# A change to a kernel

A Trainium2 kernel in Tile. Each change is traced through the code before it is run; then its result is given, and at the end why.

## The inputs

From the reference program:

~~~python
D_MODEL = 1024
BATCH = 1
SEQ = 512
DEPTH = 2
GRID_W = 64
CTX_LEN = 256
D_FF = 4 * D_MODEL
N_MOD = 6
MLA_HEADS = 8
QK_NOPE = 64
QK_ROPE = 32
QK_DIM = QK_NOPE + QK_ROPE
V_DIM = 64
MLA_WIDTH = MLA_HEADS * V_DIM
Q_LORA = 256
KV_LORA = 128
AXIS_DIM = QK_ROPE // 2
ROPE_THETA = 10000.0
Q_BLOCK = 128
SM_SCALE = 1.0 / math.sqrt(QK_DIM)
CONF_WIDTH = 256
CONF_K = 31
SC_WIDTH = 256
SC_K = 3
MIX_WIDTH = MLA_WIDTH + CONF_WIDTH + SC_WIDTH
Q_END = Q_LORA
KV_START = Q_END
KV_END = KV_START + KV_LORA
ROPE_END = KV_END + QK_ROPE
CONF_END = ROPE_END + 2 * CONF_WIDTH
IN_WIDTH = CONF_END + 3 * SC_WIDTH
EPS = 1e-6
DEPTH_2 = 1
HEAD_DIM = 64
ROPE_DIMS = HEAD_DIM // 4
ROPE_THETA_2 = 500000.0
NORM_EPS = 1e-6
NEG_INF = -1e30
NSA_HEADS = 8
NSA_KV_GROUPS = 2
NSA_Q_PER_KV = NSA_HEADS // NSA_KV_GROUPS
CMP_BLOCK = 32
CMP_STRIDE = 16
CMP_HIDDEN = 256
SLC_BLOCK = 64
SLC_TOPN = 16
FORCE_SCORE = 1e3
WIN = 512
NSA_QBLOCK = 64
DIL_PATTERNS = ((128, 1), (512, 4), (2048, 16))
def setup_inputs(seed=0):
    out = dict(first_inputs(seed))
    for name, value in second_inputs(seed + 1).items():
        if name != "x":
            out[name + "_2"] = value
    return out
def setup_inputs(seed=0):
    import zlib
    import numpy as np
    out = dict(_drawn_inputs(seed))
    spreads = {}
    factors = {'g_q': 4.124,
     'conf_dw_b': 3.534,
     'conf_ln_b': 4.733,
     'norm1_g_2': 4.546,
     'nsa_q_norm_2': 8.0,
     'nsa_k_norm_2': 8.0,
     'cmp_pe_k_2': 6.522,
     'dil_q_norm_2': 8.0,
     'dil_k_norm_2': 8.0,
     'cmp_pe_v_2': 6.922,
     'norm2_g_2': 8.0}
    for name, (base, spread) in spreads.items():
        noise = np.random.default_rng([zlib.crc32(name.encode()), seed]).standard_normal(out[name].shape)
        drawn = base * np.exp(spread * noise) if base else spread * noise
        out[name] = __import__('jax').numpy.asarray(drawn.astype(out[name].dtype))
    for name, factor in factors.items():
        out[name] = (out[name] * factor).astype(out[name].dtype)
    return out
~~~

## The kernel

This version passes the check below. Parts that the changes do not touch are left out, as marked.

~~~python
import numpy as np
import concourse.bass as bass
import concourse.tile as tile
from concourse import mybir
F32 = mybir.dt.float32
F32R = mybir.dt.float32r
BF16 = mybir.dt.bfloat16
I32 = mybir.dt.int32
AF = mybir.ActivationFunctionType
OP = mybir.AluOpType
AX = mybir.AxisListType
PSUM = bass.MemoryType.PSUM
D, S, SC, T = 1024, 512, 256, 768
NK = 8
EPS = 1e-6
# ... lines 16 to 21 left out
VOFF = {}
# ... lines 23 to 26 left out
        _o += _c
for _n, _c in (("c", 16), ("norm1_g_2", 8), ("norm2_g_2", 8), ("hn", 10), ("pe", 32)):
    VOFF[_n] = (_o, _c)
    _o += _c
NV = _o
# ... lines 32 to 38 stand in the diff
NWH = 3
NG2 = 32
GATE_AT = {"p": 1, ("c", 0): 1, ("c", 2): 1} | {("n",) + x: 1 for x in ((0, 1), (0, 3), (1, 2), (2, 0), (2, 3), (3, 2))} | {("d", jp, qb): 1 for jp in range(2) for qb in range(4) if jp + qb < 4}
NGA = 6
PQ_AT = (10, 10, 11, 12, 13)
# ... lines 44 to 62 left out
CN_P = (2, 3)
# ... lines 64 to 66 left out
AN_P = (3, 5)
# ... lines 68 to 76 left out
NTB = S // TBW
# ... lines 78 to 88 left out
def axial_tables():
    f = np.float32
    row = np.repeat(np.arange(8), 64).astype(f)
    col = np.tile(np.arange(64), 8).astype(f)
    inv = (1.0 / (f(10000.0) ** (np.arange(0, 16, 2, dtype=f) / f(16)))).astype(f)
    ar, ac = row[:, None] * inv, col[:, None] * inv
# ... lines 95 to 98 left out
    c[:, SC:] = np.cos(ang).T
    s[:, SC:] = (np.sin(ang) * sgn).T
    tq = np.concatenate([np.ones((64, T), f), c, s], 0)
    tk = np.concatenate([c, s, np.zeros((64, T), f)], 0)
    return tq, tk
def pack(inp):
    i = {k: np.asarray(v) for k, v in inp.items()}
    o = {}
    o["xT"] = i["x"][0].T.reshape(8, 128, S)
    o["cT"] = i["ctx"][0].T.reshape(8, 128, SC)
# ... lines 109 to 120 left out
    vec.append(np.tile(np.concatenate(hn, 0).T, (2, 1)))
# ... lines 122 to 149 left out
    tq, tk = axial_tables()
# ... lines 151 to 173 left out
def pack2(i, o):
# ... lines 175 to 209 left out
    c, s = rope2_tables(np.arange(S))
# ... lines 211 to 231 left out
class K:
    def __init__(self, tc, a, out):
        self.tc, self.nc, self.a, self.out = tc, tc.nc, a, out
        self.es = __import__("contextlib").ExitStack()
        self.cp = self.es.enter_context(tc.tile_pool(name="cp", bufs=1))
        self.ps = self.es.enter_context(tc.tile_pool(name="ps", bufs=4, space=PSUM))
# ... lines 238 to 243 stand in the diff
        self.n += 1
        return f"{s}_{self.n}"
    def acc(self):
        return self.ps.tile([128, 1024], F32, tag="a", name=self.nm("a"), bufs=2)
    def acc1(self):
        return self.ps.tile([128, 512], F32, tag="b", name=self.nm("b"), bufs=4)
    def t(self, tag, shape, dt=F32, bufs=None, pool=None):
        if pool is None and 512 < shape[-1] <= T + 4:
            return self.sp.tile([128, T + 4], dt, tag="g", name=self.nm(tag), bufs=NG)[:, :shape[-1]]
        return (pool or self.sp).tile(shape, dt, tag=tag, name=self.nm(tag), bufs=bufs)
    def split(self, raw, shape):
        nc = self.nc
        hi = self.t("wh", shape, F32R, NWH, self.wp)
        lo = self.t("wl", shape, F32R, NWH, self.wp)
        nc.scalar.copy(hi, raw)
        nc.vector.tensor_tensor(lo, raw, hi, op=OP.subtract)
        return hi, lo
    def wunit(self, ap, shape=(128, 8, 128)):
        raw = self.t("raw", list(shape), F32, NRAW, self.wp)
        self.nc.sync.dma_start(out=raw, in_=ap)
        return self.split(raw, list(shape))
    def take(self, key, hold=False):
        if not self.ready:
            self.ready.append((self.plan[0][0], self.plan.popleft()[1]()))
        k, w = self.ready.popleft()
        assert k == key, (k, key)
        self.held += hold
        while self.plan and len(self.ready) + self.held + (not hold) < NWH:
            self.ready.append((self.plan[0][0], self.plan.popleft()[1]()))
# ... lines 273 to 289 left out
    def ct(self, tag, w):
        return self.t("PTq", [128, 512], F32, 6)[:, :w]
    def rstd(self, mean_ps, n, t=None):
        nc = self.nc
        v, y = (t(x, n) if t else self.t(x, [128, T])[:, :n] for x in ("rs_v", "rs_y"))
        nc.scalar.activation(y, mean_ps, AF.Abs_reciprocal_sqrt, bias=self.eps)
        nc.scalar.activation(v, y, AF.Square)
        nc.vector.scalar_tensor_tensor(v, mean_ps, EPS, v, op0=OP.add, op1=OP.mult)
        nc.vector.scalar_tensor_tensor(y, v, 3.0, y, op0=OP.subtract, op1=OP.mult)
        return y
# ... lines 300 to 302 left out
    def cols_rstd(self, p, n):
        nc = self.nc
        m = n // 128
        x, y, h, u = (self.t("rc", [128, 8], bufs=16)[:, :m] for _ in range(4))
        nc.vector.tensor_scalar(x, p[:, :m], EPS, None, op0=OP.add)
        nc.vector.tensor_scalar(y.bitcast(I32), x.bitcast(I32), -0.5, 1597463007.0, op0=OP.mult, op1=OP.add)
        nc.vector.tensor_tensor(h, y, y, op=OP.mult)
        nc.vector.tensor_tensor(h, h, x, op=OP.mult)
        nc.vector.scalar_tensor_tensor(y, h, 3.0, y, op0=OP.subtract, op1=OP.mult)
        nc.vector.scalar_tensor_tensor(h, y, CUB[0] / 4, y, op0=OP.mult, op1=OP.mult)
        nc.vector.tensor_tensor(h, h, x, op=OP.mult)
        nc.vector.scalar_tensor_tensor(u, h, CUB[1], h, op0=OP.subtract, op1=OP.mult)
# ... lines 315 to 344 left out
    def sumsq_add(self, acc, c, n, dst=None):
# ... lines 346 to 350 left out
        nc.vector.tensor_tensor(acc, acc, s, op=OP.add)
        return acc
    def setup(self):
# ... lines 354 to 372 left out
        self.eps = cp.tile([128, 1], F32, name="eps")
        nc.gpsimd.memset(self.eps, EPS)
        self.load_xc()
        self.x = [cp.tile([128, S], F32, name=f"x{k}") for k in range(8)]
        for k in range(8):
            nc.sync.dma_start(out=self.x[k][:, :256], in_=a["xT"][k, :, :256])
        o, _ = VOFF["c"]
# ... lines 380 to 382 left out
    def load_xc(self):
        self.xc = []
        for i in range(0, 8, 3):
            t = self.t("xc", [128, T])
            for k in range(i, min(i + 3, 8)):
                c = t[:, (k - i) * SC:(k - i) * SC + SC]
                self.nc.sync.dma_start(out=c, in_=self.a["cT"][k])
                self.xc.append(c)
    def xa(self, k, c0, c1):
        return self.xc[k][:, c0:c1] if c1 <= SC else self.x[k][:, c0 - SC:c1 - SC]
    def pipe(self, tasks):
        live, now = [], 0
        end = object()
        def go(g):
            n = next(g, end)
            if n is not end:
                live.append((now + n, g))
        for t in tasks:
# ... lines 401 to 405 left out
            for _, x in due:
                go(x)
        while live:
            now = min(d for d, _ in live)
            due, live[:] = [x for x in live if x[0] <= now], [x for x in live if x[0] > now]
            for _, x in due:
# ... lines 412 to 416 left out
                return
            n -= 1
    def g(self, l, name):
        o, c = VOFF[(l, name)] if l is not None else VOFF[name]
        return self.vecn[:, o:o + c]
# ... lines 422 to 433 stand in the diff
        return r
    def mod_group(self, l, g, ws):
        nc = self.nc
        p = self.acc1()
# ... lines 438 to 444 stand in the diff
            nc.tensor.transpose(q[:, c * 128:c * 128 + 128], row[:, c * 128:c * 128 + 128], self.eye)
        m = self.mod[l][:, 2 * g:2 * g + 2, :]
        nc.vector.tensor_reduce(m, q.rearrange("p (c j r) -> p c r j", c=2, j=4)[:, :, 0:2, :], axis=AX.X, op=OP.add)
        b = self.v(l, "b_mod")[:, 2 * g:2 * g + 2]
        nc.vector.tensor_tensor(m, m, b[:, :, None].to_broadcast([128, 2, 2]), op=OP.add)
    def mods(self, todo):
        def step(i):
            ws = self.mw or self.mod_load(*todo[i])
            self.mod_group(*todo[i], ws)
            self.mw = self.mod_load(*todo[i + 1]) if i + 1 < len(todo) else None
        return [lambda i=i: step(i) for i in range(len(todo))]
    def tick(self, upto=1000):
        if self.fq and self.nfq < upto:
            self.nfq += 1
            self.fq.popleft()()
    def mod_fold(self, l, j, gname, plus_one, k0, k1):
        r = self.cp.tile([128, k1 - k0, 2], F32, name=self.nm("mf"))
        g = self.g(l, gname)[:, k0:k1, None].to_broadcast([128, k1 - k0, 2])
        m = self.mod[l][:, 8 * j + k0:8 * j + k1, :]
        if plus_one:
            self.nc.vector.scalar_tensor_tensor(r, m, 1.0, g, op0=OP.add, op1=OP.mult)
# ... lines 466 to 468 left out
    def fold(self, l, j, gname, plus_one, k):
        key = l, j, k // 2
        if key not in self.folds:
            self.folds[key] = self.mod_fold(l, j, gname, plus_one, k // 2 * 2, k // 2 * 2 + 2)
        return self.folds[key][:, k % 2]
    def hbuf(self):
        return (self.t("hh", [128, T], F32R), self.t("hl", [128, T], F32R))
    def pieces(self, r):
        return [(s, max(r[0], a), min(r[1], b)) for s, a, b in ((1, 0, SC), (0, SC, T)) if r[0] < b and r[1] > a]
    def prenorm(self, l, j, gname, mean, hs, rg):
        nc = self.nc
        x0, x1 = rg
        if RT_M:
            y = self.cols_rstd(mean, x1 - x0)
            yield
            r = self.spread(mean, y, x1 - x0, self.ct if KEEP else None)
        else:
            r = self.rstd(mean, x1 - x0, self.ct)
        sh = self.mod[l][:, 8 * j:8 * j + 8, :]
        for k in range(8):
            gs = self.fold(l, j + 1, gname, True, k)
            t = self.ct("pn_t", x1 - x0)
            for s, a, b in self.pieces(rg):
                hi, lo = hs[k][0][:, a:b], hs[k][1][:, a:b]
                u = t[:, a - x0:b - x0]
                nc.vector.scalar_tensor_tensor(u, self.xa(k, a, b), gs[:, s:s + 1], r[:, a - x0:b - x0], op0=OP.mult, op1=OP.mult)
                nc.scalar.activation(hi, u, AF.Identity, bias=sh[:, k, s:s + 1])
                nc.vector.scalar_tensor_tensor(lo, u, sh[:, k, s:s + 1], hi, op0=OP.add, op1=OP.subtract)
            yield
    def chain(self, l, j, gname, Y, ssq, nxt, hs, rg):
        nc = self.nc
        x0, x1 = rg
        w = x1 - x0
        r = yield from self.rstd_of(ssq, w, 1024, RT_C, self.ct, KEEP)
        mean = None
        for k in range(8):
            t = self.ct("pn_t", w)
            mg = self.fold(l, j, gname, False, k)
            nc.vector.tensor_tensor(t, Y[k][:, x0:x1], r, op=OP.mult)
            for s, a, b in self.pieces(rg):
                x = self.xa(k, a, b)
                nc.vector.scalar_tensor_tensor(x, t[:, a - x0:b - x0], mg[:, s:s + 1], x, op0=OP.mult, op1=OP.add)
            mean = self.meansq_x(mean, k, rg, nxt)
            yield
# ... lines 513 to 519 stand in the diff
        w = x1 - x0
        s = self.ct("sqt", w)
        for _, a, b in self.pieces(rg):
            nc.scalar.activation(s[:, a - x0:b - x0], self.xa(k, a, b), AF.Square)
        if k == 0:
# ... lines 525 to 530 left out
    def lin(self, ap, hs, R, w=None, ks=None):
# ... lines 532 to 545 left out
        for p, (x0, x1) in zip(self.lin(None, hs, R, self.take(u[0])), R):
            u[1](p, x0, x1)
    def stagger(self, units, hs, stages, n, upto):
        ws = []
        for i, u in enumerate(units):
            ws.append(self.take(u[0], i + 1 < len(units)))
        for i, stage in enumerate(stages):
            for j, rg in stage:
                units[j][1](self.lin(None, hs, [rg], ws[j])[0], *rg)
# ... lines 555 to 559 left out
    def start(self, units, hs):
        rg = ALL[0]
# ... lines 562 to 564 left out
        ps = [p[:, :512], p[:, 512:], self.acc()[:, :512]]
        for i in range(4):
# ... lines 567 to 570 left out
            else:
                mean = None
                for k in range(8):
                    mean = self.meansq_x(mean, k, ALL[1])
                self.bg.append(self.prenorm(0, 0, "g_pre_mix", mean, hs, ALL[1]))
# ... lines 576 to 580 left out
        for u, p in zip(units, ps):
            u[1](p, *rg)
# ... lines 583 to 585 left out
    def to_hilo(self, src, n, dst=None):
        hi, lo = dst or (self.t("hi", [128, T], F32R)[:, :n], self.t("lo", [128, T], F32R)[:, :n])
        self.nc.scalar.copy(hi, src)
        self.nc.vector.tensor_tensor(lo, src, hi, op=OP.subtract)
        return hi, lo
# ... lines 591 to 594 left out
    def layer(self, l, hs):
        nc, a = self.nc, self.a
        last = l == 1
        RS = LAT if last else ALL
        R = [(SC, T)] if last else ALL
        c0 = R[0][0]
        n = T - c0
        C = slice(c0, T)
        streams = [p for rg in R for p in ([(0, SC, T)] if last else [(1, 0, SC), (0, SC, T)])][:1 if last else 2]
        gb = self.g(l, "g_branch")
        ms = [None] * 8
        U, CV, sgs = [], [], {}
        wc = self.g(l, "conf_dw_w")
        bc = self.v(l, "conf_dw_b")
        def conf_g(j):
# ... lines 610 to 616 stand in the diff
            CV.append(self.t("cv", [128, T]))
            sg = sgs.pop(j)
            def out(p, x0, x1):
                for s, b, e in self.pieces((x0, x1)):
                    o = 15 if s else 45
                    nc.vector.scalar_tensor_tensor(u[:, b + o:e + o], sg[:, b:e], 1.0, p[:, b - x0:e - x0], op0=OP.add, op1=OP.mult)
            return ("win", l, 5 + 2 * j), out
        todo = [(tap, j) for j in range(2) for tap in range(31)]
        def conv(m):
            for tap, j in todo[:m]:
                wt = wc[:, j * 31 + tap:j * 31 + tap + 1]
                for s, x0, x1 in streams:
                    o0 = tap + (0 if s else 30)
                    src = U[j][:, x0 + o0:x1 + o0]
                    if tap == 0:
                        nc.vector.tensor_scalar(CV[j][:, x0:x1], src, wt, bc[:, j:j + 1], op0=OP.mult, op1=OP.add)
                    else:
                        nc.vector.scalar_tensor_tensor(CV[j][:, x0:x1], src, wt, CV[j][:, x0:x1], op0=OP.mult, op1=OP.add)
            del todo[:m]
        def conf_norm():
            conv(62)
            for x0, x1 in R:
# ... lines 639 to 642 left out
                for j in range(2):
                    nc.vector.tensor_tensor(CV[j][:, x0:x1], CV[j][:, x0:x1], p, op=OP.subtract)
            sq = self.sumsq([c[:, C] for c in CV], n)
            yield CN_Y
            r = yield from self.rstd_of(sq, n, 256, RT_L, wait=RW_L)
            yield CN_Z
            for j in range(2):
                nc.vector.tensor_tensor(CV[j][:, C], CV[j][:, C], r, op=OP.mult)
                nc.scalar.activation(CV[j][:, C], CV[j][:, C], AF.Silu, scale=self.g(l, "conf_ln_g")[:, j:j + 1],
                                     bias=self.v(l, "conf_ln_b")[:, j:j + 1])
            yield CN_Z
            sq = self.sumsq([c[:, C] for c in CV], n)
            yield CN_Y
            yield from branch_norm(CV, sq, 4)
        def branch_norm(src, sq, k0):
            r = yield from self.rstd_of(sq, n, 256, RT_L, wait=RW_L)
# ... lines 659 to 662 left out
        SCV = []
        ws = self.v(l, "sc_dw_w")
        def sc_c(j):
            cg = sgs[j] = self.t("sg", [128, T])
            self.unit((("win", l, 8 + 3 * j), lambda p, x0, x1: nc.scalar.copy(cg[:, x0:x1], p)), hs, R)
            conv(NCONV)
        def sc_h(j):
            cg = sgs.pop(j)
            u = self.t("su", [128, T + 4])
            for e in (slice(0, 1), slice(SC + 1, SC + 3), slice(T + 3, T + 4)):
# ... lines 673 to 679 left out
            for tap in range(3):
                wt = ws[:, j * 3 + tap:j * 3 + tap + 1]
                for s, x0, x1 in streams:
# ... lines 683 to 686 left out
                    else:
                        nc.vector.scalar_tensor_tensor(cv[:, x0:x1], src, wt, cv[:, x0:x1], op0=OP.mult, op1=OP.add)
            SCV.append(cv)
# ... lines 690 to 694 left out
        def sc_norm():
            sq = self.sumsq([c[:, C] for c in SCV], n)
            yield 2
            yield from branch_norm(SCV, sq, 6)
        ckv, qh, KT, QT, V = [], [], [], {}, []
        kv = {}
        def kv_u():
            z = kv["z"] = self.t("zkv", [128, T])
            return ("win", l, 0), lambda p, x0, x1: nc.scalar.copy(z[:, x0:x1], p)
        def kr_u():
            tk = self.t("tk", [128, T])
            self.late = lambda: nc.gpsimd.dma_start(out=tk, in_=a["tk"])
            if last:
# ... lines 708 to 710 left out
        def kv_norm():
            sq = self.sumsq_add(None, kv["z"], T)
            yield 1
            r = yield from self.rstd_of(sq, T, 128, RT_L, wait=RW_L)
            ckv.extend(self.normed_hilo(kv["z"], r, self.g(l, "g_kv"), T))
        def kr_rows():
            kr = self.to_hilo(kv["r"], T)
            yield 1
            for i in range(4):
                KT.append((self.t("kh", [128, T], F32R), self.t("kl", [128, T], F32R)))
            for x0, x1 in ALL:
# ... lines 722 to 724 left out
                h, lo = KT[0]
                nc.scalar.copy(h[64:128, x0:x1], p[64:128])
                nc.vector.tensor_tensor(lo[64:128, x0:x1], p[64:128], h[64:128, x0:x1], op=OP.subtract)
            for i in range(1, 4):
                for e in range(2):
                    (nc.vector.tensor_copy if e else nc.scalar.copy)(KT[i][e][64:128, :], KT[0][e][64:128, :])
        zq = []
        def q_unit(j):
            z = self.t("zq", [128, T])
            self.unit((("win", l, 2 + j), lambda p, x0, x1: nc.scalar.copy(z[:, x0:x1], p)), hs, R)
            zq.append(z[:, C])
            conv(NCONV)
            if j == 1:
                sq = self.sumsq(zq, n)
                yield 1
                r = yield from self.rstd_of(sq, n, 256, RT_L, wait=RW_L)
                gq = self.g(l, "g_q")
                for i in range(2):
                    b = self.hbuf()
                    self.normed_hilo(zq[i], r, gq[:, i:i + 1], n, [x[:, C] for x in b])
                    qh.append(b)
# ... lines 746 to 755 stand in the diff
            self.mm3([p], (ckv[0][:, cs], ckv[1][:, cs]), [wt["v"]], True, True)
            for i in range(4):
                (nc.vector.tensor_copy if i % 2 else nc.scalar.copy)(V[i][:, c, :], p[:, i * 128:i * 128 + 128])
        def k_head(h):
            kh, kl = KT[h % 4]
# ... lines 761 to 765 left out
            for x0, x1 in ALL:
                p = self.acc1()[:, :x1 - x0]
                self.mm3([p], (w[0][:, h, :], w[1][:, h, :]), [(ckv[0][:, x0:x1], ckv[1][:, x0:x1])], True, True)
                nc.scalar.copy(kh[0:64, x0:x1], p[0:64])
                nc.vector.tensor_tensor(kl[0:64, x0:x1], p[0:64], kh[0:64, x0:x1], op=OP.subtract)
        def q_head(h):
# ... lines 772 to 775 left out
            for x0, x1 in R:
# ... lines 777 to 780 left out
                nc.vector.tensor_tensor(t[:, x0:x1], p, self.tq[:, x0:x1], op=OP.mult)
# ... lines 782 to 786 left out
        def att(i, c):
            nk = SC if c < 2 else T
# ... lines 789 to 796 left out
            for e in range(2):
                h = 2 * i + e
                segs = [(0, SC)] if c < 2 else ALL
# ... lines 800 to 802 left out
                nc.vector.reduce_max(mx[:, 0:1], ps[e], axis=AX.X)
                nc.vector.tensor_scalar(mx[:, 1:2], mx[:, 0:1], -SM, None, op0=OP.mult)
                P = self.t("P", [128, T])[:, :nk]
                nc.scalar.activation(P, ps[e], AF.Exp, bias=mx[:, 1:2], scale=SM, accum_out=mx[:, 2:3])
                nc.vector.reciprocal(mx[:, 3:4], mx[:, 2:3])
                nc.vector.tensor_scalar(P, P, mx[:, 3:4], None, op0=OP.mult)
                Ps.append(P)
# ... lines 810 to 812 left out
            for b0 in range(0, len(blocks), 4):
# ... lines 814 to 816 left out
                dst = self.t("PTq", [128, 512], bufs=6)
                nc.scalar.copy(dst, p)
# ... lines 819 to 823 left out
            for e in range(2):
                pr = slice(64 * e, 64 * e + 64)
                for kc in range(nkb):
                    nc.tensor.matmul(o[pr, c % 2 * 128:c % 2 * 128 + 128], V[i][:, kc, pr], PT[e * nkb + kc],
                                     start=kc == 0, stop=kc == nkb - 1, tile_position=(0, 64 * e))
            if c % 2:
                if i not in ATT:
                    ATT[i] = self.t("att", [128, T])
                nc.scalar.copy(ATT[i][:, c * 128 - 128:c * 128 + 128], po.pop((i, c // 2)))
            for rg in RS:
                if c * 128 + 128 == rg[1]:
                    sqa[rg] = self.sumsq_add(sqa.get(rg), ATT[i][:, rg[0]:rg[1]], rg[1] - rg[0])
        def att_norm(rg):
            x0, x1 = rg
            r = yield from self.rstd_of(sqa[rg], x1 - x0, 512, RT_A, wait=RW_A)
# ... lines 839 to 844 left out
        Y, sq = [], {}
        def wo_unit(i, k):
            rg = RS[i]
            x0, x1 = rg
            if i == 0:
                Y.append(self.t("y", [128, T]))
            p = self.lin(None, ms, [rg], self.take(("wo", l, i, k)), [4, 5, 6, 7, 0, 1, 2, 3])
            nc.scalar.copy(Y[k][:, x0:x1], p[0])
            sq[rg] = self.sumsq_add(sq.get(rg), Y[k][:, x0:x1], x1 - x0)
        def post(rg):
            self.bg.append(self.chain(l, 2, "g_post_mix", Y, sq[rg], (l, 3, "g_pre_mlp"), ms, rg))
        L = lambda f, *x: lambda: f(*x)
# ... lines 857 to 859 left out
        def nop():
            pass
        if last:
# ... lines 863 to 872 left out
        side = {(0, 3): sc_norm, CN_P: conf_norm, AN_P: L(att_norm, RS[0])}
        for i in range(4):
            proj = [L(f, 2 * i + 2 + e) for e in range(2) for f in (k_head, q_head)] if i < 3 else [nop] * 4
            for c in range(2, 6) if last else range(6):
                tasks += [L(att, i, c), proj[c - 2] if c > 1 else nop, L(conv, NCA), side.get((i, c), tick)]
# ... lines 878 to 884 left out
        if not last:
# ... lines 886 to 889 left out
            wo_unit(1, k)
            self.adv(2)
        for _ in range(TK_P):
            self.tick(40)
        self.adv()
# ... lines 895 to 901 stand in the diff
            def out(p, x0, x1):
                t = self.t("pn_t", [128, T])
                nc.vector.tensor_scalar(t[:, x0:x1], p, 0.0, None, op0=OP.max)
                nc.vector.tensor_tensor(t[:, x0:x1], t[:, x0:x1], p, op=OP.mult)
                self.to_hilo(t[:, x0:x1], x1 - x0, [h[:, x0:x1] for h in hl])
# ... lines 907 to 912 stand in the diff
                self.stagger(us, hs, [[(j, rg) for j in range(len(us))] for rg in RS], STN, TK_B[l])
            for u in range(len(hid), 4):
                self.unit(w1_unit(4 * g + u), hs, R)
                if g < 6:
                    self.tick(TK_M[l])
            if g == 7:
                hs = None if last else [self.hbuf() for _ in range(8)]
            for RR in [R] if g < 7 else [[r] for r in (RS if last else [(512, T), (256, 512), (0, 256)])]:
                for dd in range(4):
                    w = self.take(("w2", l, g, dd))
                    for e in range(2):
                        d = 2 * dd + e
                        p = self.lin(None, hid, RR, (w[0][:, e::2, :], w[1][:, e::2, :]))
                        for q, rg in zip(p, RR):
                            x0, x1 = rg
                            y = Y2[d][:, x0:x1]
                            if g == 0:
                                nc.scalar.copy(y, q)
                            else:
                                nc.vector.tensor_tensor(y, y, q, op=OP.add)
                            if g == 7:
                                if not sq2:
                                    sq2["t"] = self.t("ssq", [128, T])
                                sq2[rg] = self.sumsq_add(sq2.get(rg), y, x1 - x0, sq2["t"][:, x0:x1])
                        self.adv(ADV_D)
                if g == 7:
                    rg = RR[0]
                    self.adv()
                    self.bg.append(self.chain(l, 5, "g_post_mlp", Y2, sq2[rg], None if last else (1, 0, "g_pre_mix"), hs, rg))
                    self.adv(ADV_G)
        self.adv(1000 if last else ADV_GL)
        return hs
    def g2(self, tag="g2", w=S, dt=F32):
        return self.p2.tile([128, S], dt, tag="g2", name=self.nm(tag), bufs=self.ng2)[:, :w]
    def hilo2(self, src, w=S):
        hi, lo = self.g2("hi", w, F32R), self.g2("lo", w, F32R)
# ... lines 949 to 975 stand in the diff
        nk = len(hs)
        for k in range(nk):
            self.mm3([p], (w[0][:, k, :], w[1][:, k, :]), [hs[k]], k == 0, k == nk - 1)
        return p
    def cc(self, n):
        a, b = C2OFF[n]
        return self.c2[:, a:b]
    def stackq(self, out, z, e, w=slice(0, S)):
        r, u = slice(64 * e, 64 * e + 64), slice(64 - 64 * e, 128 - 64 * e)
        self.nc.scalar.copy(out[r], z[r, w])
        self.nc.vector.tensor_tensor(out[u], z[r, w], out[r], op=OP.subtract)
    def stackk(self, z):
        r = [self.g2("zd") for _ in range(2)]
# ... lines 989 to 1004 left out
    def lin2k(self, key, hs, wide=False):
        w = self.take(key)
        p = self.acc()[:, :S] if wide else self.acc1()
# ... lines 1008 to 1011 left out
    def block2(self):
        nc, a = self.nc, self.a
        X = self.x
        L = lambda f, *x: lambda: f(*x)
        self.plan_block2()
# ... lines 1017 to 1023 stand in the diff
            self.alt = not self.alt
            src = self.lin2k(("win2", j), hs, self.alt)
            yield from rope_stages(src, gi, S, "c", "s", done)
        def rope_stages(src, gi, n, ct, st, done):
            z, sq = self.g2("z", n), self.g2("sq", n)
            nc.scalar.copy(z, src)
            nc.scalar.activation(sq, z, AF.Square)
# ... lines 1031 to 1037 stand in the diff
            nc.tensor.matmul(p, self.cc("perm"), z, start=True, stop=True)
            t = self.g2("t", n)
            nc.vector.tensor_tensor(t, p, self.cc(st), op=OP.mult)
            nc.vector.tensor_tensor(z, z, self.cc(ct), op=OP.mult)
            nc.vector.tensor_tensor(z, z, t, op=OP.add)
            g = done(z)
            if g:
                yield from g
# ... lines 1046 to 1055 left out
        def spill(name):
            def done(z):
                Z[name] = dp.tile([128, S], F32, name=f"sp_{name}")
                nc.gpsimd.dma_start(out=Z[name], in_=z)
            return done
        V = [self.p2.tile([128, 1024], F32, name=f"V2_{c}") for c in range(4)]
        gate = []
        def gates():
            p = self.lin2k(("wg2",), hs)
            z = self.g2("z")
# ... lines 1066 to 1074 left out
        def v_unit(part, c):
# ... lines 1076 to 1082 left out
            (nc.scalar.copy if c % 2 else nc.vector.tensor_copy)(V[c][:, part * 256:part * 256 + 256], p)
            if c == 3:
                self.held -= 1
        o_pe, _ = VOFF["pe"]
        ZZ, cmp = {}, {}
        def cmp_in(n):
            p = self.lin2k(("win2", 6 + n), hs)
            pe = self.vec[:, o_pe + 16 * n:o_pe + 16 * n + 16]
            zb = self.g2("zb")
            nc.vector.tensor_copy(zb, p)
            for g in range(2):
                zz, zs = self.g2("zz"), self.g2("zs")
                nc.gpsimd.dma_start(out=zs[0:64], in_=zb[64 * g:64 * g + 64])
                nc.gpsimd.dma_start(out=zs[64:128, 0:S - 16], in_=zb[64 * g:64 * g + 64, 16:S])
                nc.gpsimd.memset(zs[64:128, S - 16:S], 0.0)
                nc.vector.tensor_tensor(zz.rearrange("p (c l) -> p c l", l=16), zs.rearrange("p (c l) -> p c l", l=16),
                                        pe[:, None, :].to_broadcast([128, 32, 16]), op=OP.add)
# ... lines 1100 to 1212 left out
        def nsa(i, qb):
# ... lines 1214 to 1243 left out
            for g in range(2):
                row = slice(64 * g, 64 * g + 64)
# ... lines 1246 to 1265 left out
        def dil_q(jp, g, hf):
# ... lines 1267 to 1271 left out
            hi, lo = self.g2("qhi", S, F32R), self.g2("qlo", S, F32R)
# ... lines 1273 to 1281 left out
        def dil(jp, qb):
# ... lines 1283 to 1323 left out
            for e in range(2):
                row = slice(64 * e, 64 * e + 64)
# ... lines 1326 to 1331 left out
        def merge_gate(j):
            t = self.g2("mg")
            nc.scalar.copy(t, self.lin2k(("win2", 20 + j), hs))
            spill(f"mg{j}")(t)
        def merge_load(j):
            t = self.g2("mg")
# ... lines 1338 to 1341 left out
        def up(i, d):
# ... lines 1343 to 1345 left out
            else:
                nc.vector.tensor_tensor(s1[d], s1[d], p, op=OP.mult)
                nc.vector.tensor_tensor(M[d], M[d], s1[d], op=OP.add)
                M[d] = self.hilo2(M[d])
        def nop():
            pass
# ... lines 1352 to 1360 left out
        for j in DIL_ORDER:
            jp, g, c = (j - 8) // 6, (j - 8) % 6 // 2, (j - 8) % 2
            dil_u.append(L(rope_unit, j, 4 + 3 * c + g, spill(("dk" if c else "dq", jp, g))))
        gates_ = [L(merge_gate, j - 20) for j in GATE_ORDER]
        def fill(spot):
            return [gates_.pop(0) for _ in range(GATE_AT.get(spot, 0))] or [nop]
# ... lines 1367 to 1370 left out
        for at, t in zip(PQ_AT, pq):
            dil_u.insert(at, t)
        tasks += dil_u
        for i in range(4):
            for qb in range(4):
                if qb == 2 and i < 3:
                    tasks += [L(lambda i, qb: (pad(i + 1), (yield from nsa(i, qb))), i, qb)]
# ... lines 1378 to 1380 left out
        at = {}
# ... lines 1382 to 1388 left out
        assert not gates_
        self.pipe(tasks)
        YH.extend(self.hilo2(YN[i]) for i in range(4))
        for d in range(8):
            M.append(merge_load(2 * d))
# ... lines 1394 to 1399 left out
        for d in range(8):
            p = self.lin2k(("wo2", d), M)
            nc.vector.tensor_tensor(X[d], X[d], p, op=OP.add)
            sq = self.g2("sq")
            nc.scalar.activation(sq, X[d], AF.Square)
# ... lines 1405 to 1411 stand in the diff
        iota = self.p2.tile([128, 128], F32, name="iota")
        i0, i1 = C2OFF["iota"]
        nc.gpsimd.dma_start(out=iota, in_=a["cst2"][:, i0:i1])
        skr = self.p2.tile([128, 256], F32, name="skr")
        nc.sync.dma_start(out=skr, in_=a["skb"])
        sk = (self.p2.tile([128, 256], F32R, name="skh"), self.p2.tile([128, 256], F32R, name="skl"))
        nc.scalar.copy(sk[0], skr)
        nc.vector.tensor_tensor(sk[1], skr, sk[0], op=OP.subtract)
        dp = self.es.enter_context(self.tc.tile_pool(name="dp", bufs=1, space=bass.MemoryType.DRAM))
        G = dp.tile([NTB, 128, 128, TBW], F32, name="G")
        rg = self.es.enter_context(self.tc.tile_pool(name="rg", bufs=1))
        fr = self.es.enter_context(__import__("contextlib").ExitStack())
        rt = fr.enter_context(self.tc.tile_pool(name="rt", bufs=1))
        SCO = {}
        for h in range(8):
            p = self.lin2(a["wpq"][h], hs)
            q = self.g2("q")
            nc.scalar.copy(q, p)
# ... lines 1430 to 1434 left out
            for b in range(4):
                if h % 2 == 0:
                    SCO[b, h // 2] = self.t("sco", [128, 512], F32, 16, rt)
                nc.scalar.copy(SCO[b, h // 2][:, 256 * (h % 2):256 * (h % 2) + 256], p[:, 256 * b:256 * b + 256])
        ET = [rt.tile([128, S], F32, name=n) for n in ("e1T", "e2T", "gT")]
        GT = [rt.tile([128, S], F32R, name=n) for n in ("ghT", "glT")]
# ... lines 1441 to 1451 left out
        def route(b):
# ... lines 1453 to 1461 left out
            while i < 16:
# ... lines 1463 to 1465 left out
                nc.vector.tensor_tensor(dst, v[:, :, 0, i:i + n, None].to_broadcast([128, 8, n, w]),
                                        v[:, :, 1, None, 0:w].to_broadcast([128, 8, n, w]), op=OP.add)
# ... lines 1468 to 1476 left out
            nc.vector.tensor_tensor(gz, sc, sc[:, :, 0:1].to_broadcast([128, 8, 16]), op=OP.subtract)
            nc.scalar.activation(gz, gz, AF.Exp)
            nc.vector.tensor_reduce(gs[:, :, 0], gz, axis=AX.X, op=OP.add)
# ... lines 1480 to 1514 left out
        def weights(tb, share):
            gst = self.t("gst", [128, 128, TBW], bufs=2, pool=rt)
            for t8 in range(0, TBW, 4):
# ... lines 1518 to 1536 left out
                lo = self.t("glo", [128, 4, 128], bufs=1, pool=rt)
                nc.scalar.copy(lo, q[:, :, 1])
                nc.vector.tensor_tensor(gst[:, :, t8:t8 + 4].rearrange("p e t -> p t e"), q[:, :, 0], lo, op=OP.add)
# ... lines 1540 to 1559 left out
        def up(e, ahead):
            p = self.lin2(a["pu"][e], hs)
            ga = self.t("ga", [128, S], bufs=NGA, pool=rg)
            nc.scalar.activation(ga, p, AF.Gelu_apprx_tanh)
            if ahead:
                GA[e] = dp.tile([128, S], F32, name=f"GA{e}")
# ... lines 1566 to 1575 left out
        fr.close()
        rb = self.es.enter_context(self.tc.tile_pool(name="rb", bufs=1))
        for g in range(16):
# ... lines 1579 to 1582 left out
            for e in range(8):
                if 8 * g + e in GA:
                    ga = self.t("ga", [128, S], bufs=NGA, pool=rg)
# ... lines 1586 to 1590 left out
                hi = self.t("hid", [128, S], F32R, 18, rb)
                lo = self.t("hid", [128, S], F32R, 18, rb)
                nc.scalar.copy(hi, ga)
                nc.vector.tensor_tensor(lo, ga, hi, op=OP.subtract)
                hid.append((hi, lo))
            for d in range(8):
                p = self.lin2(a["pv"][g, d], hid)
                nc.vector.tensor_tensor(X[d], X[d], p, op=OP.add)
    def build(self, upto=None):
        nc = self.nc
        deque = __import__("collections").deque
# ... lines 1602 to 1608 stand in the diff
        hs = [self.hbuf() for _ in range(8)]
        mean = None
        for k in range(8):
            mean = self.meansq_x(mean, k, ALL[0])
        slots = {2: (("cu", T + 60, 2), ("cu", T + 60, 2), ("mg", T, None)), 6: (("mraw", T, 3),) * 3, 3: (("PTq", 512, 6),) * 4}
        load = lambda g: self.mod_load(0, g, slots.get(g, (("mg", T, None),) * 3))
        ws = {g: load(g) for g in (0, 4)}
        norm = self.prenorm(0, 0, "g_pre_mix", mean, hs, ALL[0])
# ... lines 1617 to 1625 left out
            next(norm)
        self.feed = feed
        self.fq.extend(self.mods([(0, g) for g in range(8, 24)] + [(1, g) for g in range(24)]))
        hs = self.layer(0, hs)
        if upto != "l0":
# ... lines 1631 to 1637 stand in the diff
            hs = self.block2()
            s2.close()
        if upto is None:
            self.p2 = self.es.enter_context(self.tc.tile_pool(name="p3", bufs=1))
            self.ng2 = 4
# ... lines 1643 to 1645 left out
        self.es.close()
def kernel(**inputs):
    import concourse.bacc as _bacc
    from concourse.bass_utils import run_bass_kernel_spmd as _run
# ... lines 1650 to 1652 left out
    for n, a in packed.items():
        arrays[f"in_{n}_dram"] = a
        aps[n] = nc.dram_tensor(f"in_{n}_dram", a.shape, mybir.dt.from_np(a.dtype), kind="ExternalInput").ap()
    out = nc.dram_tensor("out_0_dram", (8, 128, S), F32, kind="ExternalOutput").ap()
# ... lines 1657 to 1660 left out
    return np.ascontiguousarray(y.reshape(D, S).T)[None]
~~~

## The check

Each version is built for the chip and then run in the instruction-level simulator with its race detector on. The run must end, and the outputs must be finite and agree with the reference within bounds. A version can fail by a data race, a semaphore race, a deadlock, NaN or inf, wrong values, a read of memory that it has not written, or a refusal by the build. The simulator fills memory that was never written with NaN and refuses most reads of bytes that still belong to an earlier tile. Tile gives a tile its slot at its first write; tiles of one tag take their slots in the order in which the code first writes them, while other ready work may be reordered; a deadlock over slots is found when the kernel is built.

## Change 1, to the kernel above

~~~diff
--- before.py
+++ after.py
@@ -32,7 +32,7 @@
 _s = np.float32(0.375 ** 0.5)
 _a = np.float32(_s * 10 / 3)
 CUB = float(_s), float(_a), float(np.float32(1 - float(_s) ** 2 + float(_a) * float(_s)))
-NG = 37
+NG = 33
 ALL = [(0, 512), (512, 768)]
 LAT = [(256, 512), (512, 768)]
 NRAW = 3
@@ -238,6 +238,8 @@
         self.wp = self.es.enter_context(tc.tile_pool(name="wp", bufs=3))
         self.s1 = self.es.enter_context(__import__("contextlib").ExitStack())
         self.sp = self.s1.enter_context(tc.tile_pool(name="sp", bufs=2))
+        self.s0 = __import__("contextlib").ExitStack()
+        self.sq = self.s0.enter_context(tc.tile_pool(name="sq", bufs=2, side="right"))
         self.n = 0
         self.alt = False
     def nm(self, s):
@@ -422,12 +424,13 @@
     def v(self, l, name):
         o, c = VOFF[(l, name)] if l is not None else VOFF[name]
         return self.vec[:, o:o + c]
-    def mod_load(self, l, g, tags=(("mraw", T, 3),) * 3):
+    def mod_load(self, l, g, tags=(("mraw", 768, 3),) * 3):
         r = []
         k = 0
         for tag, w, bufs in tags:
             n = min(w // 256, 8 - k)
-            w = self.t(tag, [128, w], bufs=bufs, pool=self.sp if bufs else None)[:, :256 * n].rearrange("p (k n) -> p k n", n=256)
+            pool = None if not bufs else self.sp if tag == "PTq" else self.sq
+            w = self.t(tag, [128, w], bufs=bufs, pool=pool)[:, :256 * n].rearrange("p (k n) -> p k n", n=256)
             self.nc.sync.dma_start(out=w, in_=self.a["wmod"][l, g, :, k:k + n])
             r += [w[:, j] for j in range(n)]
             k += n
@@ -438,7 +441,7 @@
         for k in range(8):
             j = 32 * (k % 4)
             nc.tensor.matmul(p[j:j + 32, 0:256], self.cs[:, k, :], ws[k], start=k < 4, stop=k >= 4, tile_position=(0, j))
-        row = self.t("mrow", [128, 256], bufs=1)
+        row = self.t("mrow", [128, 256], bufs=1, pool=self.sq)
         nc.scalar.copy(row, p[:, :256])
         q = p[:, 256:]
         for c in range(2):
@@ -513,7 +516,7 @@
         if nxt:
             yield from self.prenorm(*nxt, mean, hs, rg)
         else:
-            self.mean[rg] = mean
+            yield from self.norm2("norm1_g_2", self.x, mean, (x0 - SC, x1 - SC), self.hs2, self.ct)
     def meansq_x(self, p, k, rg, nxt=True):
         nc = self.nc
         x0, x1 = rg
@@ -610,7 +613,7 @@
             sg = sgs[j] = self.t("sg", [128, T])
             return ("win", l, 4 + 2 * j), lambda p, x0, x1: nc.scalar.activation(sg[:, x0:x1], p, AF.Tanh, scale=0.5)
         def conf_a(j):
-            u = self.t("cu", [128, T + 60], bufs=2)
+            u = self.t("cu", [128, T + 60], bufs=2, pool=self.sq)
             for e in (slice(0, 15), slice(SC + 15, SC + 45), slice(T + 45, T + 60)):
                 nc.gpsimd.memset(u[:, e], 0.0)
             U.append(u)
@@ -746,10 +749,10 @@
         wt = {}
         def v_load():
             wt["v"] = self.take(("wv", l))
-            self.tq = self.t("tq", [128, T])
+            self.tq = self.t("tq", [128, T], bufs=1, pool=self.sq)
             nc.gpsimd.dma_start(out=self.tq, in_=a["tq"])
             for _ in range(4):
-                V.append(self.t("V", [128, T]).rearrange("p (c v) -> p c v", c=6))
+                V.append(self.t("V", [128, T], bufs=4, pool=self.sq).rearrange("p (c v) -> p c v", c=6))
         def v_unit(c):
             p = self.acc1()
             cs = slice(c * 128, c * 128 + 128)
@@ -895,7 +898,8 @@
         post(RS[1])
         self.adv(ADV_P)
         hs = ms
-        Y2 = [self.t("y", [128, T]) for _ in range(8)]
+        Y2 = [] if last else [self.t("V", [128, T], bufs=4, pool=self.sq) for _ in range(4)]
+        Y2 += [self.t("y", [128, T]) for _ in range(8 - len(Y2))]
         sq2 = {}
         def w1_unit(u):
             hl = self.hbuf()
@@ -907,6 +911,11 @@
             hid.append(hl)
             return ("w1", l, u), out
         for g in range(8):
+            if last and g == 6:
+                assert not self.fq
+                self.s0.close()
+                self.hp = self.es.enter_context(self.tc.tile_pool(name="hp", bufs=1, side="right"))
+                self.hs2 = self.hs_tiles()
             hid = []
             if g == 0:
                 us = [w1_unit(u) for u in range(3)]
@@ -949,27 +958,20 @@
         self.nc.scalar.copy(hi, src)
         self.nc.vector.tensor_tensor(lo, src, hi, op=OP.subtract)
         return hi, lo
-    def rstd2(self, mean_ps, n):
+    def hs_tiles(self):
+        return [[self.hp.tile([128, S], F32R, tag="hs", name=self.nm("hs"), bufs=16) for _ in range(2)] for _ in range(8)]
+    def norm2(self, gname, X, mean, rg, hs, t):
         nc = self.nc
-        v, y = self.g2("rv", n), self.g2("ry", n)
-        nc.scalar.activation(y, mean_ps, AF.Abs_reciprocal_sqrt, bias=self.eps)
-        nc.scalar.activation(v, y, AF.Square)
-        nc.vector.scalar_tensor_tensor(v, mean_ps, EPS, v, op0=OP.add, op1=OP.mult)
-        nc.vector.scalar_tensor_tensor(y, v, 3.0, y, op0=OP.subtract, op1=OP.mult)
-        return y
-    def norm2(self, gname, X, mean):
-        nc = self.nc
+        x0, x1 = rg
         g = self.g(None, gname)
-        hs = [[self.hp.tile([128, S], F32R, tag="hs", name=self.nm("hs"), bufs=16) for _ in range(2)] for _ in range(8)]
-        for (x0, x1), m in mean.items():
-            r = self.rstd2(m, x1 - x0)
-            for k in range(8):
-                t = self.g2("t", x1 - x0)
-                hi, lo = (h[:, x0:x1] for h in hs[k])
-                nc.vector.scalar_tensor_tensor(t, X[k][:, x0:x1], g[:, k:k + 1], r, op0=OP.mult, op1=OP.mult)
-                nc.scalar.copy(hi, t)
-                nc.vector.tensor_tensor(lo, t, hi, op=OP.subtract)
-        return hs
+        r = self.rstd(mean, x1 - x0, t)
+        for k in range(8):
+            y = t("t", x1 - x0)
+            hi, lo = (h[:, x0:x1] for h in hs[k])
+            nc.vector.scalar_tensor_tensor(y, X[k][:, x0:x1], g[:, k:k + 1], r, op0=OP.mult, op1=OP.mult)
+            nc.scalar.copy(hi, y)
+            nc.vector.tensor_tensor(lo, y, hi, op=OP.subtract)
+            yield
     def lin2(self, ap, hs, shape=(128, 8, 128)):
         w = self.wunit(ap, shape)
         p = self.acc1()
@@ -1017,7 +1019,7 @@
         dp = self.s2.enter_context(self.tc.tile_pool(name="db", bufs=1, space=bass.MemoryType.DRAM))
         self.c2 = self.p2.tile([128, NC2], F32, name="c2")
         nc.gpsimd.dma_start(out=self.c2, in_=a["cst2"][:, :NC2])
-        hs = self.norm2("norm1_g_2", X, {(x0 - SC, x1 - SC): m for (x0, x1), m in self.mean.items()})
+        hs = self.hs2
         Z = {}
         o_hn, _ = VOFF["hn"]
         def rope_unit(j, gi, done):
@@ -1031,7 +1033,7 @@
             yield 1
             p = self.acc1()[:, :n]
             nc.tensor.matmul(p, self.cc("bdo"), sq, start=True, stop=True)
-            r = self.rstd2(p, n)
+            r = self.rstd(p, n, self.g2)
             nc.vector.scalar_tensor_tensor(z, z, self.vecn[:, o_hn + gi:o_hn + gi + 1], r, op0=OP.mult, op1=OP.mult)
             yield 1
             p = self.acc1()[:, :n]
@@ -1405,7 +1407,10 @@
             if d == 0:
                 mean = self.acc()[:, :S]
             nc.tensor.matmul(mean, self.ones[1024], sq, start=d == 0, stop=d == 7)
-        return self.norm2("norm2_g_2", X, {(0, S): mean})
+        hs = self.hs_tiles()
+        for _ in self.norm2("norm2_g_2", X, mean, (0, S), hs, self.g2):
+            pass
+        return hs
     def peer(self, hs):
         nc, a = self.nc, self.a
         X = self.x
@@ -1602,7 +1607,7 @@
         self.setup()
         self.fq, self.bg, self.mw, self.nfq = deque(), deque(), None, 0
         self.plan, self.ready, self.held = deque(), deque(), 0
-        self.folds, self.mean = {}, {}
+        self.folds = {}
         self.plan_layer(0)
         self.plan_layer(1)
         self.mod = [self.cp.tile([128, 48, 2], F32, name=f"mod{l}") for l in range(2)]
@@ -1631,7 +1636,6 @@
             self.layer(1, hs)
         self.s1.close()
         if upto in (None, "b2"):
-            self.hp = self.es.enter_context(self.tc.tile_pool(name="hp", bufs=1))
             s2 = self.s2 = self.es.enter_context(__import__("contextlib").ExitStack())
             self.p2 = s2.enter_context(self.tc.tile_pool(name="p2", bufs=1))
             self.ng2 = NG2
~~~

### Trace

1. The hunks, in order.
   - `NG` 37 to 33: slots of tag "g", 772 fp32 each.
   - New pool `sq` in the separate stack `s0`, `side="right"`.
   - `mod_load`: "mraw" and "cu" go to `sq`, "PTq" stays in `sp`.
   - "mrow" moves to `sq`.
   - `chain` without `nxt` runs `norm2` instead of storing `self.mean[rg]`.
   - "cu", "tq" (1 slot) and "V" (4 slots) move to `sq`.
   - `Y2`: in layer 0, four tiles come from tag "V"; in layer 1 all eight are "y".
   - In layer 1 at `g == 6`: `s0.close()`, then `hp` opens on the right and `hs2` is made.
   - `rstd2` goes; `norm2` becomes a generator over one range.
   - `block2`, `rope_stages`, the second norm and `build` follow these names.

2. Space in the layers. A "g" slot is 772*4 = 3088 bytes, padded to 3104. Four fewer free 12416. "mraw" (3*3072 = 9216), "mrow" (1024) and "cu" (2*3328 = 6656, padded) only change pool. "tq" and "V" add 5*3072 = 15360. The net growth is 2944 bytes. `sq` holds 9216+1024+6656+3072+12288 = 32256. At `g == 6` `hp` takes 16*2048 = 32768 in its place, 512 more, so the peak there grows by 3456 bytes. The absolute total needs left-out tags ("wh" is printed, the constants in `cp` and many small tags are not), so it cannot be formed. After `s1.close()`, `hp` has the same size as before and only the side differs. A small risk remains open.

3. Is "V" in layer 0 safe when shared with `Y2`? The four `V` tiles are written in `v_unit` and read by the matmuls in `att`. All `att` tasks are written before `wo_unit` and the MLP. The first write of `Y2[0..3]` is `nc.scalar.copy(y, q)` at `g == 0`, later in the code. The four slots become free with no dependence on `Y2`.

4. Is the reverse handover safe? Layer 1 makes `V` in `v_load`, and its first write is the copy in `v_unit`. The old `Y2` is read by `chain(0, 5)`, whose last range (0,256) may still be in `bg` when layer 1 starts. `v_unit` multiplies `ckv`, which comes from `zkv`, the projection of `hs` over the full T. That includes columns 0 to 256 of `hs`, written by the prenorm at the end of that chain. Those writes must stand before the projection reads them, so the chain's reads of `Y2` precede the first `V` write. No slot cycle follows.

5. Does "tq" with one slot block? Layer 1 writes it by `nc.gpsimd.dma_start(out=self.tq, ...)` after layer 0's `q_head` reads, all written long before. This closes at once.

6. Do 33 "g" slots suffice? In layer 0's MLP: `hs` 16, "xc" 3 (eight chunks by threes), `Y2` 4 in "g", `hid` 4*2 = 8, "pn_t" 1: 32. "ssq" at `g == 7` is first written after the last `w1` read of `hs`, when 16 slots come free. Layer 1: 16 + 8 + 8 + 1 = 33, exactly full, provided "xc" is dead. `meansq_x` and `chain` touch `xc` only for columns below SC, and layer 1 has `RS = LAT`, so its last use is layer 0's chain and the prenorm for layer 1. The count holds at 33.

7. Does the start of layer 0's MLP overrun? `Y` 8, `ms` 16, "xc" 3 and three units' `hid` 6 with one "pn_t" make 34 while the second chain is pending. The third unit's last tile then needs one slot more. `Y[k]` is freed by the chain's reads, which take work tiles from `self.ct` (tag "PTq") rather than "g" and do not depend on `hid`. Ready work may be reordered, so a `Y` slot frees; there is no cycle. In attention, five tiles left "g" while four slots were lost, which gives one spare. The start-up order of the "mg" tiles lies in left-out lines. Known there: 16 for `hs`, 3 for "xc" and 6 for the groups 0 and 4 give 25, and each "mg" is freed by its own matmuls.

8. Is anything in `sq` alive at `s0.close()`? Layer 1's `V`, `tq` and `cu` are read only in attention and convolution, before the MLP. "mraw" and "mrow" serve `mods`, and `assert not self.fq` demands all 40 groups done. `tick(TK_M[l])` stands under `g < 6`, and `chain(1, 5)` needs groups 20 to 23 of `mod[1]` at `g == 7`. The printed code has no tick between `g == 6` and that chain, so the correct base must already have emptied the queue. For the last step `self.mw` is None, so no tile is prefetched. `hp` over those bytes is a pool reuse that Tile orders as it does `p2` over `sp`.

9. Pool order. `s0` is not in `es`, and `hp` is entered in `es` after `s1`. `s1.close()` drops `sp` from the left while `hp` stays on the right, and later `p2`, `p3`, `rg` and `rt` stack on the left. The two sides do not cross.

10. `norm2` in the chain. For rg (256,512) it receives (0,256), for (512,768) it gets (256,512). `X[k][:, x0:x1]` is the residual in its own columns, as `xa` subtracts SC. `mean` is complete after eight `meansq_x`, with the same shape that the old `rstd2` took. `r` has width 256 and `hs[k][:, x0:x1]` matches. Each half of the 16 tiles is written, so all 512 columns exist before `block2` reads. `adv(1000)` covers the eight extra yields per range.

11. Does "PTq" with six slots cycle? `rs_v`, `rs_y` and one `y` per k are needed; `rs_y` is held through eight k and each `y` dies after its subtract. The chain's own `r` and `t` are dead by then. `rstd` keeps the arithmetic of `rstd2`: `y` gets the reciprocal root, `v` its square, then two combined operations. Operands are PSUM or SBUF on ScalarE and VectorE, one PSUM input each, as the Trainium skill's PSUM page requires.

12. The second norm: `hs_tiles()` asks for 16 new "hs" slots, first written after `X[d]` is final, hence after all `lin2k` reads of `hs2`. `rstd(p, n, self.g2)` calls `g2("rs_v", n)`, which fits its signature. Other uses of `rstd2` or `self.mean` in left-out lines cannot be checked.

13. Forecast: no certain fault is found. The riskiest new access is layer 1's `V` write into slots last held by `Y2`, closed by `kv_u` reading all of `hs`. What remains is unseen space margin and start-up slot order. The version should pass.

Verdict before the run: it passes the check (chance of passing: 79 in 100).

### Result

The version passed the check.

## Why change 1 passed

A near version deadlocked:

~~~text
DeadlockException: Deadlock detected!
Tile hl_994_5357 (needed by I-5418, InstTensorTensor from kernel.py::592) is waiting for a slot of tag 'g' of pool 'sp' (bufs=33); all of that tag's slots are held by hh_383_2263, hh_397_2317, hh_650_3477, hh_654_3496, hh_686_3637, hh_689_3643, hh_698_3670, hh_702_3692, hh_966_5179, hh_980_5268, hh_993_5356, hl_384_2264, hl_398_2318, hl_651_3478, hl_655_3497, hl_687_3638, hl_690_3644, hl_699_3671, hl_703_3693, hl_967_5180, hl_981_5269, pn_t_1000_5414, xc_763_4015, xc_764_4019, xc_765_4023, y_859_4504, y_860_4505, y_861_4506, y_862_4507, y_863_4508, y_864_4509, y_865_4510, y_866_4511.
[cut]
~~~

From that version to this one:

~~~diff
--- before.py
+++ after.py
@@ -899,5 +899,6 @@
         self.adv(ADV_P)
         hs = ms
-        Y2 = [self.t("y", [128, T]) for _ in range(8)]
+        Y2 = [] if last else [self.t("V", [128, T], bufs=4, pool=self.sq) for _ in range(4)]
+        Y2 += [self.t("y", [128, T]) for _ in range(8 - len(Y2))]
         sq2 = {}
         def w1_unit(u):
~~~

The change cuts tag "g" with `NG = 33`, and layer 0's MLP could most easily have overrun it. In the group loop "g" holds 16 tiles of `hs`, 3 of "xc", 8 of a full `hid` group and one "pn_t", 28 in all. `Y2 = [] if last else [self.t("V", [128, T], bufs=4, pool=self.sq) for _ in range(4)]` puts four of the eight outputs in `V` slots that attention has finished with. Four stay in "g", so the count is 32.

The near version kept all eight in "g", which needs 36. Its message lists 33 holders: 8 `hs` pairs, two `hid` pairs and `hh_993_5356`, one "pn_t", 3 "xc" and 8 "y". The consecutive "y" names point to `Y2`, likely. `hl_994_5357` is the third unit's low half. No holder can leave: "y" and "xc" are needed by the post-MLP chain, `hs` by later `w1` reads, `hid` by `w2` after the fourth unit, and "pn_t" by the waiting subtract.

Layer 1 has no live "xc", so eight "y" there make 16 + 8 + 8 + 1 = 33, exactly full. The rule comes from the code's `bufs=NG` and the message.

On a chip. No chip run of this version is shown, and a pass in the simulator leaves that open.

The trace in hindsight. The forecast was right. Step 6 decided it: its 32 for layer 0 and 33 for layer 1 recount correctly, and the near version's holder list has the same make-up with eight "y" for four. Steps 3 and 4 supply the other half, that the `V` slots are free for `Y2` and are handed back. The pass settles the space margin of step 2, the 34-against-33 opening and the start-up of step 7, and the empty `fq` of step 8. Step 8 rested on a guess about the base, and steps 2, 7 and 12 partly on left-out lines. Step 13 names the `V` handover as the riskiest access, though the near run shows the slot count was the tight place.

To carry over. When a change lowers a shared tag's slot count and moves some of its tiles elsewhere, count the tiles that must be live together in each phase and layer, including the accumulators that live to the end of a loop.
